# A change to a kernel

A Trainium2 kernel in raw Bass. Each change is traced through the code before it is run; then its result is given, and at the end why.

## The inputs

From the reference program:

~~~python
D_MODEL = 1024
BATCH = 1
SEQ = 512
DEPTH = 1
F32 = jnp.float32
EPS = 1e-6
MEM_LEN = 256
GRID_W = 64
CONV_W = 3
ML_HEADS = 4
ML_HEAD_DIM = 128
ML_WIDTH = ML_HEADS * ML_HEAD_DIM
ML_CHUNK = 64
NA_HEADS = 8
NA_HEAD_DIM = 64
NA_WIDTH = NA_HEADS * NA_HEAD_DIM
NA_WIN_ROWS_MAX = 8
NA_WIN_COLS = 16
XA_HEADS = 4
XA_HEAD_DIM = 128
XA_WIDTH = XA_HEADS * XA_HEAD_DIM
N_BRANCHES = 3
D_FF = 2816
IN_SPLITS = (ML_WIDTH, ML_WIDTH, ML_WIDTH, ML_WIDTH, 4 * ML_HEADS, 3 * NA_WIDTH, XA_WIDTH, N_BRANCHES * D_MODEL)
IN_WIDTH = sum(IN_SPLITS)
NEG_INIT = -1e30
DEPTH_2 = 2
N_A = DEPTH_2 // 2
N_B = DEPTH_2 - N_A
N_HEADS = 16
HEAD_DIM = D_MODEL // N_HEADS
Q_BLOCK = 128
_drawn_inputs = setup_inputs
def setup_inputs(seed=0):
    out = dict(first_inputs(seed))
    for name, value in second_inputs(seed + 1).items():
        if name != "x":
            out[name + "_2"] = value
    return out
def setup_inputs(seed=0):
    import zlib
    import numpy as np
    out = dict(_drawn_inputs(seed))
    spreads = {}
    factors = {'b_ml_igate': 8.0,
     'b_ml_conv': 7.156,
     'ml_norm_g': 2.826,
     'na_rpb': 5.397,
     'mem_norm_g': 8.0,
     'b_merge_gate': 8.0,
     'b_ffn_conv': 4.186,
     'attn_norm_2': 3.394,
     'ffn_norm_2': 5.395,
     'kv_norm_2': 28.728,
     'k_norm_2': 32.707,
     'q_norm_2': 27.253}
    for name, (base, spread) in spreads.items():
        noise = np.random.default_rng([zlib.crc32(name.encode()), seed]).standard_normal(out[name].shape)
        drawn = base * np.exp(spread * noise) if base else spread * noise
        out[name] = __import__('jax').numpy.asarray(drawn.astype(out[name].dtype))
    for name, factor in factors.items():
        out[name] = (out[name] * factor).astype(out[name].dtype)
    return out
~~~

## The kernel

This version passes the check below. Parts that the changes do not touch are left out, as marked.

~~~python
import numpy as np
import concourse.bass as bass
from concourse import mybir
F32 = mybir.dt.float32
F32R = mybir.dt.float32r
ALU = mybir.AluOpType
ACT = mybir.ActivationFunctionType
AX = mybir.AxisListType
P = 128
D = 1024
KB = D // P
S = 512
# ... lines 13 to 17 left out
NSLOT = 4
LO_PARTS = 4
UW = KB * P
# ... lines 21 to 102 left out
    if _prev is not None and _prev[0] in ("memv", "nav", "mlv"):
# ... lines 104 to 117 left out
U, O = {}, {}
_u, _o = NATT, NL1
for _n, _nu, _no in (("merge", len(MRG), len(MRG)), ("out", 8, 8), ("up0", 44, 44), ("down0", 24, 8), ("ain", 24, 24),
                     ("aout", 8, 8), ("up1", 44, 44), ("down1", 24, 8), ("f", 1, 1), ("fv", 8, 0), ("fa", 24, 0)):
    U[_n], O[_n] = _u, _o
    _u, _o = _u + _nu, _o + _no
FA_L = 5
FA_LAST = FA_PAIRS - 1
FA_USE = {p: {n: j for j, n in enumerate(("q", "g", "qs", "k", "ks") if p == FA_LAST
                                         else ("k", "q", "ks", "g", "qs"))} for p in range(FA_PAIRS)}
FA_UNITS = [("q", "g", "k") if p == FA_LAST else ("k", "q", "g") for p in range(FA_PAIRS)]
FA_SLOTS = 3 * FA_PAIRS
FA_PARTS = (((3, 0),), ((2, 0),), ((1, 0), (0, 2 * P)))
FA_N = (4 * P, 3 * P, 3 * P)
FA_G = len(FA_PARTS)
FA_STEPS = FA_G * FA_PAIRS
LATE_KEYS = (("mlk", 1), ("mlk", 2), ("mlk", 3))
def fa_step(n):
    return n - 4 if 4 <= n < FA_STEPS + 4 else None
_o = O["fa"] + FA_L * FA_PAIRS
for _n, _nu, _no in (("bout", 8, 8), ("up2", 44, 44), ("down2", 24, 8)):
    U[_n], O[_n] = _u, _o
    _u, _o = _u + _nu, _o + _no
# ... lines 141 to 147 stand in the diff
EARLY_F = 6
assert len(KINDS) == FB and KINDS.endswith("WP")
PARTS = {"P": ("p0", "p1", "p2", "p3"), "W": ("11", "12", "s1", "22", "s2", "s4", "s3")}
MAKE = {"P": ("p0", "p1", "p2", "p3"), "W": ("22", "11", "12", "s1", "s2", "s4", "s3")}
ENDS = {"p1": 1, "s4": 1, "p3": 2, "s3": 2}
RAW_AT = {"p0": (0, 0), "p1": (0, 1), "p2": (1, 0), "p3": (1, 1), "11": (0, 0), "12": (0, 1), "22": (1, 1),
          "s1": (1, 1), "s2": (0, 0), "s4": (0, 1), "s3": (1, 0)}
POS, BEFORE = {}, [0]
for _m in range(PAIR0, FB):
    for _q in PARTS[KINDS[_m]]:
        POS[_m, _q] = len(POS)
    BEFORE.append(BEFORE[-1] + len(PARTS[KINDS[_m]]) - 2)
SKIP = -len(POS) % (2 * NSLOT)
POS = {_k: _p + SKIP for _k, _p in POS.items()}
AT_POS = {_p: _k for _k, _p in POS.items()}
SPL = {"x": 0, "mem": 8, "out": 16, "down0": 24, "aout": 32, "down1": 40, "bout": 48}
NORM = {"x": 0, "mem": 1, "out": 2, "down0": 3, "aout": 4, "down1": 5, "bout": 6}
def two_blocks(nc, A, out):
    line = 512
    top = [(nc.sbuf_base + 63) // 64 * 64]
# ... lines 168 to 186 left out
    XH = fixed("XH", [P, KB, S], F32R)
    XL = fixed("XL", [P, KB, S], F32R)
    RAW = fixed("RAW", [P, NSLOT, UW])
    WH = fixed("WH", [P, NSLOT, UW], F32R)
    WL = fixed("WL", [P, NSLOT, UW], F32R)
    R = fixed("R", [P, S])
    RM = fixed("RM", [P, M])
    SS = fixed("SS", [P, S])
    at_sq = top[0]
    SQ = fixed("SQ", [P, S])
# ... lines 197 to 257 left out
    AH, AL = AHL[:, :, 0, :], AHL[:, :, 1, :]
# ... lines 259 to 274 left out
    XD = at("XD", 28, [P, 4, HK, HM])
    TL = at("TL", 28, [P, 4, HK, HM], F32R)
    TH = at("TH", 12, [P, 4, HK, HM], F32R)
    FIRST, RUN, MID = SQ[:, 0:HM], SQ[:, HM:S], SS[:, 0:HM]
    bank = [nc.alloc_psum_tensor(f"bank{b}", [P, S], F32) for b in range(8)]
    LB = bank[0:2]
    SB = bank[2:4]
    TRB = bank[4:6]
    OB = bank[6:8]
    NB = bank[7]
    UA, UU = bank[7], bank[6]
    WP = {1: bank[2][:, 0:HM], 2: bank[3][:, 0:HM], 5: bank[4][:, 0:HM], 4: bank[5][:, 0:HM],
          6: bank[4][:, HM:S], 3: bank[2][:, HM:S], 7: bank[3][:, HM:S]}
    gates_d = nc.dram_tensor("gates_scratch", [1, 64, S], F32, kind="Internal").ap()
    fc_d = nc.dram_tensor("forget_scratch", [16, S], F32, kind="Internal").ap()
    sem = nc.alloc_semaphore
    raw_full = [sem(f"raw_full{s}") for s in range(NSLOT)]
    hi_ready, lo_ready, unit_done = sem("hi_ready"), sem("lo_ready"), sem("unit_done")
    lin_free = sem("lin_free")
    first_lo = [sem("first_lo0"), sem("first_lo1")]
    par_ready = sem("par_ready")
    steady = sem("steady")
    par_rest = sem("par_rest")
    x_in, par_in, mem_in, consts, masks = [sem(f"x_in{h}") for h in range(4)], sem("par_in"), [sem(f"mem_in{h}") for h in range(2)], sem("consts"), sem("masks")
    sq_ready, split_ready, parted = sem("sq_ready"), sem("split_ready"), sem("parted")
    xh_ready, x_sum = sem("xh_ready"), sem("x_sum")
    fin_sum = sem("fin_sum")
    norm_sum, r_ready = sem("norm_sum"), sem("r_ready")
    epi_done, half_act, v_src, v_ready = sem("epi_done"), sem("half_act"), sem("v_src"), sem("v_ready")
    extra_full = sem("extra_full")
    vn_in = [sem("vn_in0"), sem("vn_in1")]
    s_full, s_read, mx_ready, p_exp, p_ready = (sem(n) for n in ("s_full", "s_read", "mx_ready", "p_exp", "p_ready"))
    t_full, t_out, pv_done, o_free = sem("t_full"), sem("t_out"), sem("pv_done"), sem("o_free")
    bias_in = [sem("bias_in0"), sem("bias_in1")]
    bias_ready = sem("bias_ready")
    gate_dve, gate_act, gates_out, ue_in = sem("gate_dve"), sem("gate_act"), sem("gates_out"), sem("ue_in")
    gate_low = sem("gate_low")
    e_ready, ms_full, ms_read, mp_ready, mpv_done, nd_free = (
        sem(n) for n in ("e_ready", "ms_full", "ms_read", "mp_ready", "mpv_done", "nd_free"))
    kt_full, ks_ready, es_arg, es_ready, qe_ready, st_full, c_ready = (
        sem(n) for n in ("kt_full", "ks_ready", "es_arg", "es_ready", "qe_ready", "st_full", "c_ready"))
    h_ready, h_rs, y_arg, y_done = (sem(n) for n in ("h_ready", "h_rs", "y_arg", "y_done"))
    yh_ready, yl_ready = sem("yh_ready"), sem("yl_ready")
    mg_arg, mg_act, mrg, mrg_hi, mrg_lo = (sem(n) for n in ("mg_arg", "mg_act", "mrg", "mrg_hi", "mrg_lo"))
    conv_ready, glu_ready, ff_ready, ffh_ready, ffl_ready = (
        sem(n) for n in ("conv_ready", "glu_ready", "ff_ready", "ffh_ready", "ffl_ready"))
    a_ready, ah_ready, al_ready = sem("a_ready"), sem("ah_ready"), sem("al_ready")
    fgate_dve, fgate_act, fc_out = sem("fgate_dve"), sem("fgate_act"), sem("fc_out")
    cb_in = [sem("cb_in0"), sem("cb_in1")]
    q_raw, q_sq, q_lo, q_sum, q_rs, fg_ready = (
        sem(n) for n in ("q_raw", "q_sq", "q_lo", "q_sum", "q_rs", "fg_ready"))
    col_sum, v_full, f_v, f_g, f_epi = (sem(n) for n in ("col_sum", "v_full", "f_v", "f_g", "f_epi"))
    fs_full, fs_read, fp_exp, fp_ready, ft_full, ft_out, fpv, fo_free, fy = (
        sem(n) for n in ("fs_full", "fs_read", "fp_exp", "fp_ready", "ft_full", "ft_out", "fpv", "fo_free",
                         "fy"))
    f_mask = sem("f_mask")
    oh_ready, ol_ready, bout_read = sem("oh_ready"), sem("ol_ready"), sem("bout_read")
# ... lines 332 to 337 stand in the diff
        return slice(2 * (g % 2) + j, 2 * (g % 2) + j + 1)
    def half_of(t, g, j):
        return t[:, j, M * (g % 2):M * (g % 2) + M]
    HBANK = [bank[4][:, 0:3 * (P + 1)].rearrange("p (q e) -> p q e", e=P + 1),
             bank[5][:, 0:3 * (P + 1)].rearrange("p (q e) -> p q e", e=P + 1),
             bank[6][:, 0:2 * (P + 1)].rearrange("p (q e) -> p q e", e=P + 1)]
    def h_place(d, q):
        return (d, q) if q < 3 else (2, d)
    def h_den(d, q):
        return 3 * d + q if q < 3 else 6 + d
    def mixer_bank(o):
        return {LEV[("nav", 0)]: bank[6], LEV[("xq", 0)]: bank[4]}.get(o, LB[o % 2])
    def width(u):
        j = u - U["merge"]
        return UW // 2 if 0 <= j < len(MRG) and MRG[j][0] == "br" else UW
    def blk(t, n):
        return t[:, bass.ds(n, 1), :].rearrange("p o s -> p (o s)")
    def quarter(t, s, h):
        return t[:, s, h * UW // 2:(h + 1) * UW // 2]
    def made(of_quarter, of_unit, l, m, q, order=MAKE):
        if q in ENDS:
            return of_unit, U[f"up{l}"] + 2 * m + ENDS[q]
        names = [n for n in order[KINDS[m]] if n not in ENDS]
        return of_quarter, l * BEFORE[-1] + BEFORE[m - PAIR0] + names.index(q) + 1
    def used(l, m, q):
        return made(w_used, unit_done, l, m, q, PARTS)
    def used_before(l, m, q):
        p = POS[m, q] - 2 * NSLOT
        while p >= 0 and p not in AT_POS:
            p -= 2 * NSLOT
        if p < 0:
            return unit_done, U[f"up{l}"] + 2 * PAIR0 + p // 2 + 1
        return used(l, *AT_POS[p])
    def tile_at(l, m, q):
        p = POS[m, q]
        return (U[f"up{l}"] + p // 2) % NSLOT, p % 2
# ... lines 374 to 379 stand in the diff
        return ("k", "q")[s] if p < FA_LAST else ("q", "k")[s]
    def f_head(p, s):
        return (FK if f_name(p, s) == "k" else FQ)[:, p % 2, :]
    def f_bank(p, use):
        return LB[(O["fa"] + FA_L * p + FA_USE[p][use]) % 2]
    BOUT = [bank[7], LB[O["bout"] % 2], LB[(O["bout"] + 1) % 2], bank[2], bank[3], bank[4], bank[5], bank[6]]
    def fa_slots(slot):
        for n in range(FA_SLOTS):
            slot(n // 3, n % 3, fa_step(n))
    block = nc.Block()
    block.__enter__()
    @block.sync
    def _(sp):
        def load(u0, j, i, per, src, width):
            s = (u0 + j) % NSLOT
            if u0 + j >= NSLOT:
                sp.wait_ge(lo_ready, i * per + (u0 + j - NSLOT + 1))
            sp.dma_start(RAW[:, s, 0:width], src).then_inc(raw_full[s], 16)
        def stream(name, w, iters, per):
# ... lines 399 to 468 left out
        for n in range(KB):
            sp.wait_ge(lin_free, O["down2"] + n + 3)
# ... lines 471 to 473 left out
    def _(pool):
        def lo(u0, j, i, per):
# ... lines 476 to 478 left out
            for c in range(parts):
                w = slice(c * UW // LO_PARTS, (c + 1) * UW // LO_PARTS)
                last = nc.gpsimd.tensor_tensor(WL[:, s, w], RAW[:, s, w], WH[:, s, w].bitcast(F32), ALU.subtract)
# ... lines 482 to 484 left out
        def lo_forget():
            s = U["f"] % NSLOT
            pool.wait_ge(hi_ready, U["f"] + 1)
            raw, w = (t[:, s, :].rearrange("p (k c) -> p k c", c=P) for t in (RAW, WH))
            nc.gpsimd.tensor_tensor(w[:, :, 32:48], raw[:, :, 0:16], w[:, :, 0:16].bitcast(F32), ALU.subtract)\
                .then_inc(lo_ready, 1)
        def lo_gate(u):
            s = u % NSLOT
            pool.wait_ge(hi_ready, u + 1)
            raw, w = (t[:, s, :].rearrange("p (n c) -> p n c", c=32) for t in (RAW, WH))
# ... lines 495 to 503 left out
        def low_quarter(l, m, q):
            (s, h), (s_raw, h_raw) = tile_at(l, m, q), raw_at(l, m, q)
            pool.wait_ge(*made(w_hi, hi_ready, l, m, q))
            for c in range(2):
                w = slice(h * UW // 2 + c * 2 * P, h * UW // 2 + (c + 1) * 2 * P)
                r = slice(h_raw * UW // 2 + c * 2 * P, h_raw * UW // 2 + (c + 1) * 2 * P)
                last = nc.gpsimd.tensor_tensor(WL[:, s, w], RAW[:, s_raw, r], WH[:, s, w].bitcast(F32), ALU.subtract)
            last.then_inc(made(w_lo, lo_ready, l, m, q)[0], 1)
        def up_lows(name, l):
            for j in range(2 * PAIR0):
                lo(U[name], j, 0, 0)
            for m in range(PAIR0, FB):
                for q in MAKE[KINDS[m]]:
# ... lines 517 to 584 left out
        def lo_parted(n):
            s = (U["bout"] + n) % NSLOT
            pool.wait_ge(hi_ready, U["bout"] + n + 1)
            for w in [slice(c * 2 * P, min((c + 1) * 2 * P, KEND)) for c in range(LO_PARTS)]:
                nc.gpsimd.tensor_tensor(WL[:, s, w], RAW[:, s, w], WH[:, s, w].bitcast(F32), ALU.subtract)
# ... lines 590 to 601 left out
    def _(act):
        A_ = nc.scalar.activation
        def hi(u0, j, i, per):
            if not isinstance(i, int) or u0 + j + i * per < NUNITS:
# ... lines 606 to 610 left out
                A_(WH[:, s, w], RAW[:, s, w], ACT.Copy).then_inc(hi_ready, 1)
# ... lines 612 to 651 left out
        for t, (un, st) in enumerate(SLOTS):
# ... lines 653 to 703 left out
            for ts in lagging(st, 1):
                g = SIDX[ts]
                for j in range(2):
# ... lines 707 to 709 left out
                    A_(half_of(PT, g, j), TRB[j][:, 0:M], ACT.Copy).then_inc(t_out, 1)
            for n in MEM_SPLIT.get(t, ()):
                mem_split(n)
            for n in YH_SLOT.get(st, ()):
                if n < 8:
# ... lines 715 to 718 left out
                    A_(YH[n][:], Y[:, n, :], ACT.Copy).then_inc(yh_ready, 1)
# ... lines 720 to 723 left out
            if 1 in finishing(st):
# ... lines 725 to 734 left out
                for q in range(TB):
                    last = A_(HQ[:, q, :], HQ[:, q, :], ACT.Copy, scale=HS[:, q:q + 1])
# ... lines 737 to 769 left out
        for j, (kind, n, b) in enumerate(MRG):
# ... lines 771 to 776 left out
            elif b == 2:
                act.wait_ge(mrg, n + 1)
                A_(GH[n][:], TA[:], ACT.Copy).then_inc(mrg_hi, 1)
        def residual(name, iters, per, outs, gain, last=False, unrolled=None, have=0):
            def body(i, at_end, after=None):
                for j in range(per):
# ... lines 783 to 786 left out
                    if (j + 1) % (per // outs) == 0:
                        n = j // (per // outs)
                        nn = i * outs + n
                        if not last:
                            act.wait_ge(lin_free, i * outs + (O[name] + n + 3))
# ... lines 792 to 799 left out
            else:
# ... lines 801 to 807 left out
                if name == "down0":
                    act.preload_act_table_set(LN_EXP)
                    act.wait_ge(fin_sum, 1)
                    A_(TD[:], bank[6][:], ACT.Ln, scale=1.0 / D, bias=EPSC[:, 1:2])
# ... lines 812 to 819 left out
        def up(name, l, gain, fn):
            def part(n):
                act.wait_ge(conv_ready, FB * l + n + 1)
                if FB * l + n:
                    act.wait_ge(ff_ready, FB * l + n)
                A_(TD[:], TC[:], fn).then_inc(glu_ready, 1)
            def f_high(n):
                act.wait_ge(ff_ready, FB * l + n + 1)
                A_(FH[:, n, :], FR[:, n, :], ACT.Copy).then_inc(ffh_ready, 1)
            def diff_hi(c, t):
                act.wait_ge(x_diff, 4 * l + c + 1)
                A_(TH[:, t, :, :], XD[:, t, :, :], ACT.Copy).then_inc(xd_hi, 1)
            def whole(u):
                hi(u, 0, 0, 0)
            def hi_quarter(m, q):
                (s, h), (s_raw, h_raw) = tile_at(l, m, q), raw_at(l, m, q)
                if q in ("p0", "p2", "11", "22"):
                    u = U[name] + 2 * m + RAW_AT[q][0]
                    act.wait_ge(raw_full[u % NSLOT], 16 * (u // NSLOT + 1))
                elif q in SUMS:
                    act.wait_ge(w_sum, 4 * wino_index(l, m) + SUMS.index(q) + 1)
                act.wait_ge(*used_before(l, m, q))
# ... lines 842 to 848 stand in the diff
                A_(XG[:, k, :], X[:, k, :], ACT.Identity, scale=col(gain, k)).then_inc(xg_ready, 1)
            part(0)
            whole(u0 + 4)
            whole(u0 + 5)
            diff_hi(0, 0)
            diff_hi(1, 2)
            part(1)
            whole(u0 + 6)
            whole(u0 + 7)
            diff_hi(2, 1)
            diff_hi(3, 3)
            part(2)
            early = 0
            for x in range(PAIR0 - 1, FB - 1):
                m = x + 1
                make = MAKE[KINDS[m]]
                for q in make[0:3] if KINDS[m] == "W" else make[0:2]:
                    hi_quarter(m, q)
                if KINDS[x - 1] == "W":
                    part(x - 1)
                if KINDS[x] == "W":
                    first_copy(x)
                for q in make[3:5] if KINDS[m] == "W" else make[2:4]:
# ... lines 872 to 874 left out
                if KINDS[x] == "P":
# ... lines 876 to 896 left out
        up("up0", 0, "fg0", ACT.Gelu_apprx_tanh)
        residual("down0", 2, 12, 4, "ag0")
        with act.Fori(0, 2) as i:
            for n in range(4):
# ... lines 901 to 903 left out
                A_(blk(AH, i * 4 + n), TA[:], ACT.Copy).then_inc(ah_ready, 1)
        residual("aout", 2, 4, 4, "fg1")
        up("up1", 1, "fg1", ACT.Silu)
# ... lines 907 to 921 left out
        def o_split(n):
# ... lines 923 to 925 left out
            A_(AH[:, n, :], FY[:, n, :], ACT.Copy).then_inc(oh_ready, 1)
        def hi_parted(n):
# ... lines 928 to 932 left out
            A_(WH[:, s, 0:KEND], RAW[:, s, 0:KEND], ACT.Copy)
            A_(WEH[:, n, :], RAW[:, s, KEND:UW], ACT.Copy).then_inc(hi_ready, 1)
        def hi_behind(n):
# ... lines 936 to 938 left out
            A_(WH[:, s, :], RAW[:, s, :], ACT.Copy).then_inc(hi_ready, 1)
# ... lines 940 to 968 left out
        def turned(pp, g):
            c = FA_G * pp + g
            for j in range(2):
# ... lines 972 to 974 left out
                A_(FP[:, j, 0:FA_N[g]], TRB[j][:, 0:FA_N[g]], ACT.Copy).then_inc(ft_out, 1)
        def values_out(h):
            for t in range(TB):
# ... lines 978 to 981 left out
                A_(FV[:, 4 * h:4 * h + 4, t, :], bank[2 + t][:].rearrange("p (n c) -> p n c", c=P), ACT.Copy,
                   scale=RC[:, 2 * t:2 * t + 1]).then_inc(f_v, 1)
        act.wait_ge(col_sum, 1)
        A_(RC[:], bank[6][:, 0:2 * TB], ACT.Ln, scale=1.0 / D, bias=EPSC[:, 0:1])
# ... lines 986 to 1039 left out
        up("up2", 2, "fg2", ACT.Silu)
        residual("down2", 2, 12, 4, None, last=True)
    @block.vector
    def _(dve):
        v = nc.vector
        def split(src, n, name, g, h, l, width=S, acc=SS):
            c = SPL[name] + n
            dve.wait_ge(sq_ready, c + 1)
            v.tensor_tensor(acc[:, 0:width], acc[:, 0:width], (SQ, TE)[c % 2][:, 0:width], ALU.add)
# ... lines 1049 to 1051 left out
        dve.sem_inc(lin_free, 2)
# ... lines 1053 to 1061 left out
        def x_add(n):
            dve.wait_ge(sq_ready, n + 1)
            v.tensor_tensor(SS[:], SS[:], SB[n % 2][:], ALU.add).then_inc(x_sum, 1)
# ... lines 1065 to 1084 left out
        def read_lin(ev, out_, in1, scalar=None):
# ... lines 1086 to 1089 left out
            if scalar is None:
                v.tensor_tensor(out_, in0, in1, ALU.mult).then_inc(lin_free, 1)
            else:
                v.scalar_tensor_tensor(out=out_, in0=in0, scalar=scalar, in1=in1, op0=ALU.mult,
                                       op1=ALU.mult).then_inc(lin_free, 1)
        def conv3(c, taps, n, bias, off):
            mid = 0 - off
            w = [col(x, n) for x in taps]
            if bias is not None:
                v.tensor_scalar(TC[:], c[:], w[mid], col(bias, n), ALU.mult, ALU.add)
# ... lines 1100 to 1102 left out
            for k in range(3):
# ... lines 1104 to 1107 left out
                if d < 0:
                    last = v.scalar_tensor_tensor(out=TC[:, -d:S], in0=c[:, 0:S + d], scalar=w[k],
                                                  in1=TC[:, -d:S], op0=ALU.mult, op1=ALU.add)
                else:
                    last = v.scalar_tensor_tensor(out=TC[:, 0:S - d], in0=c[:, d:S], scalar=w[k],
                                                  in1=TC[:, 0:S - d], op0=ALU.mult, op1=ALU.add)
            return last
        MC = 0.25 * 128 ** -0.5
        def half_done(kind, n, count):
            dve.wait_ge(y_arg, count)
            v.scalar_tensor_tensor(out=(Q if kind == "mlq" else K)[:, n % 2, :], in0=TA[:], scalar=1.0,
                                   in1=TC[:], op0=ALU.add, op1=ALU.mult)
        def head_out(h):
# ... lines 1121 to 1136 left out
            for q in range(TB):
                b, n = h_place(1, q)
                c = h_den(1, q)
                last = v.scalar_tensor_tensor(out=HQ[:, q, :], in0=HBANK[b][:, n, 0:P], scalar=ND[:, c:c + 1],
                                              in1=HQ[:, q, :], op0=ALU.mult, op1=ALU.add)
            last.then_inc(nd_free, 1)
            dve.drain().then_inc(h_ready, 1)
        def ml_factors(h):
# ... lines 1145 to 1147 left out
            v.tensor_tensor(e[:, 0:n], a[:, P - 1:n * P:P], UT[:, 0:n, h], ALU.add)
            v.tensor_tensor(e[:, n:2 * n], b[:, P:n * P + 1:P], UT[:, 1:TB, 32 + h], ALU.add)
# ... lines 1150 to 1152 left out
        def ml_diagonal(h):
# ... lines 1154 to 1156 left out
            for d in range(2):
                for n in range(TB - 1):
                    c = n + d
                    i = (TB - 1) * d + n
                    last = v.tensor_scalar(KS[:, d, n, :], bank[3][:, c * P:(c + 1) * P], e[:, i:i + 1], None, ALU.mult)
# ... lines 1162 to 1164 left out
            for d in range(2):
                last = v.scalar_tensor_tensor(out=DG[:, d, :], in0=bank[2][:], scalar=MC, in1=DG[:, d, :],
# ... lines 1167 to 1173 left out
        def ml_state(h):
# ... lines 1175 to 1185 left out
            v.tensor_copy(CT[:, 0, 0, :], bank[7][:, 0:P + 1])
            v.tensor_copy(CT[:, 1, n - 1, :], bank[3][:, (n - 1) * (P + 1):n * (P + 1)])
            for i in range(1, n):
                dve.drain()
                v.scalar_tensor_tensor(out=CT[:, 0, i, :], in0=CT[:, 0, i - 1, :], scalar=e[:, 2 * n + i - 1:2 * n + i],
                                       in1=bank[7][:, i * (P + 1):(i + 1) * (P + 1)], op0=ALU.mult, op1=ALU.add)
                j = n - 1 - i
                last = v.scalar_tensor_tensor(out=CT[:, 1, j, :], in0=CT[:, 1, j + 1, :],
                                              scalar=e[:, 3 * n - 1 + j:3 * n + j],
                                              in1=bank[3][:, j * (P + 1):(j + 1) * (P + 1)], op0=ALU.mult, op1=ALU.add)
# ... lines 1196 to 1200 left out
        def branch(gates, b, bank_):
            v.scalar_tensor_tensor(out=gates[b], in0=gates[b], scalar=1.0, in1=bank_[:], op0=ALU.add, op1=ALU.mult)\
                .then_inc(lin_free, 1)
            dve.drain()
            if b == 1:
                v.tensor_tensor(gates[0], gates[0], gates[1], ALU.add)
# ... lines 1207 to 1209 left out
        for t, (un, st) in enumerate(SLOTS):
            if st and st[0] in ("xa", "na"):
# ... lines 1212 to 1214 left out
                for j in range(2):
# ... lines 1216 to 1222 left out
                    v.tensor_tensor_reduce(out=half_of(SX, g, j), in0=SB[j][:, 0:M], in1=b, scale=1.0, scalar=NEG,
                                           op0=ALU.add, op1=ALU.max, accum_out=MX[:, turn_of(g, j)])\
# ... lines 1225 to 1264 left out
            if t == GATE_T + 4:
# ... lines 1266 to 1271 left out
                v.tensor_tensor(GU[:, 1, :], GT[:, 2, :], GU[:, 0, :], ALU.add).then_inc(gate_dve, 1)
# ... lines 1273 to 1312 left out
            for e in EXTRA[t]:
                extras += 1
                dve.wait_ge(extra_full, extras)
                b = LB[LEV[e] % 2]
                if e[0] == "ht":
                    v.scalar_tensor_tensor(out=Y[:, 8 + e[1], :], in0=SO[:, e[1] % 2, :], scalar=1.0, in1=b[:],
                                           op0=ALU.add, op1=ALU.mult).then_inc(lin_free, 1)
# ... lines 1320 to 1332 left out
                if kind == "gate":
                    v.tensor_scalar(d, b, -1.0, None, ALU.mult).then_inc(lin_free, 1)
                else:
                    v.tensor_copy(d, b).then_inc(lin_free, 1)
                dve.drain().then_inc(v_ready, 1)
            if t == GATE_T + 1:
                dve.wait_ge(gate_low, 64)
                v.scalar_tensor_tensor(out=TA[:], in0=TA[:], scalar=col("gb"), in1=SS[:], op0=ALU.add, op1=ALU.add)
# ... lines 1341 to 1345 left out
            if t == GATE_T + 3:
# ... lines 1347 to 1350 left out
                v.tensor_tensor_scan(GT[0:32, 2, :], TE[0:32, :], GT[0:32, 1, :], 0.0, ALU.mult, ALU.add)
                v.tensor_tensor_scan(GT[32:64, 2, ::-1], TE[32:64, :], GT[32:64, 1, ::-1], 0.0, ALU.mult,
                                     ALU.add)
# ... lines 1354 to 1358 left out
        for j, (kind, n, b) in enumerate(MRG):
            gates = [EG[(3 * n + c) % EARLY][:] for c in range(3)]
            bank_ = LB[(O["merge"] + j) % 2]
            dve.wait_ge(unit_done, U["merge"] + j + 1)
            if kind == "mg":
                done += 1
                v.tensor_tensor(TA[:], bank_[:], R[:], ALU.mult).then_inc(lin_free, 1)
# ... lines 1366 to 1369 left out
            if b == 2:
                v.tensor_tensor(gates[0], gates[0], gates[2], ALU.add)
# ... lines 1372 to 1376 left out
        def residual(name, iters, per, outs, gain, last=False, unrolled=None, banks=None):
# ... lines 1378 to 1381 left out
            def body(i):
                for n in range(outs):
# ... lines 1384 to 1387 left out
                    b = banks[nn] if banks else LB[(O[name] + n) % 2]
                    v.tensor_tensor(blk(X, nn), blk(X, nn), b[:], ALU.add).then_inc(lin_free, 1)
                    if not last:
                        dve.drain()
                        dve.wait_ge(sq_ready, i * outs + (SPL[name] + n + 1))
                        v.tensor_tensor(SS[:], SS[:], SQ[:], ALU.add)
                        if name == "down0":
                            v.tensor_tensor(TC[:], TC[:], TE[:], ALU.add)
# ... lines 1396 to 1411 left out
        def up(name, l, off, taps, bias):
            banks = LB[O[name] % 2], LB[(O[name] + 1) % 2]
            def first_out(n):
                dve.wait_ge(unit_done, U[name] + 2 * n + 1)
                v.tensor_tensor(UA[:], banks[0][:], R[:], ALU.mult).then_inc(lin_free, 1)
                dve.drain()
                conv3(UA, taps, n, bias, off).then_inc(conv_ready, 1)
            def glu(n):
                dve.wait_ge(glu_ready, FB * l + n + 1)
                v.tensor_tensor(FR[:, n, :], UU[:], TD[:], ALU.mult).then_inc(ff_ready, 1)
                dve.drain()
            def second_out(n):
                dve.wait_ge(unit_done, U[name] + 2 * n + 2)
                v.tensor_tensor(UU[:], banks[1][:], R[:], ALU.mult).then_inc(lin_free, 1)
# ... lines 1426 to 1436 left out
            b11, b12 = XG[:, 0:HK, 0:HM], XG[:, 0:HK, HM:S]
            b21, b22 = XG[:, HK:KB, 0:HM], XG[:, HK:KB, HM:S]
            first_out(0)
            dve.wait_ge(xg_ready, KB * l + HK)
# ... lines 1441 to 1449 left out
            diff_lo(1, 2)
            second_out(1)
            first_out(2)
            diff_lo(2, 1)
            diff_lo(3, 3)
            second_out(2)
            def weight_sums(m):
                w = wino_index(l, m)
                a11, a12, a21, a22 = (quarter(RAW, *raw_at(l, m, q)) for q in ("11", "12", "s3", "22"))
                dve.wait_ge(*made(w_lo, lo_ready, l, m, "22"))
                v.tensor_tensor(a22, a21, a22, ALU.add).then_inc(w_sum, 1)
                dve.wait_ge(*made(w_lo, lo_ready, l, m, "11"))
                dve.drain()
                v.tensor_tensor(a21, a11, a21, ALU.subtract).then_inc(w_sum, 1)
                dve.drain()
                v.tensor_tensor(a11, a22, a11, ALU.subtract).then_inc(w_sum, 1)
                dve.wait_ge(*made(w_lo, lo_ready, l, m, "12"))
                dve.drain()
                v.tensor_tensor(a12, a12, a11, ALU.subtract).then_inc(w_sum, 1)
# ... lines 1469 to 1492 stand in the diff
            early = 0
            for x in range(PAIR0 - 1, FB - 1):
                if KINDS[x - 1] == "W":
                    pair_second(x - 1)
                if KINDS[x + 1] == "W":
                    weight_sums(x + 1)
                if KINDS[x - 1] == "W":
                    glu(x - 1)
                if KINDS[x] == "W":
                    pair_first(x)
                    continue
                first_out(x)
                second_out(x)
                if x >= FB + 1 - 2 * EARLY_F and early < EARLY_F:
                    f_low(early)
                    early += 1
            m = FB - 2
            pair_second(m)
            glu(m)
# ... lines 1512 to 1521 left out
        up("up0", 0, -1, ("fc00", "fc01", "fc02"), "fb0")
        residual("down0", 2, 12, 4, "ag0")
        with dve.Fori(0, 2) as i:
            for n in range(4):
                for r, dst in enumerate((TE, TD, TA)):
                    j = 3 * n + r
                    dve.wait_ge(unit_done, i * 12 + (U["ain"] + j + 1))
                    v.tensor_tensor(dst[:], LB[(O["ain"] + j) % 2][:], SS[:], ALU.mult).then_inc(lin_free, 1)
# ... lines 1530 to 1542 left out
        up("up1", 1, -2, ("fc10", "fc11", "fc12"), None)
# ... lines 1544 to 1555 left out
        v.tensor_tensor(FC[:, 2, :], LB[O["f"] % 2][32:48, :], R[32:48, :], ALU.mult)
        v.tensor_tensor(FC[:, 1, :], LB[O["f"] % 2][0:16, :], R[0:16, :], ALU.mult).then_inc(lin_free, 1)
        dve.drain()
        v.tensor_tensor(FC[:, 1, :], FC[:, 1, :], FC[:, 2, :], ALU.add)
        other_split(KB - 1)
        dve.drain()
        v.tensor_scalar(FC[:, 1, :], FC[:, 1, :], col("bf", 0, slice(0, 16)), None, ALU.add)
# ... lines 1563 to 1575 left out
        def raw_head(p, s, j):
            dve.wait_ge(unit_done, U["fa"] + 3 * p + j + 1)
            v.tensor_tensor(f_head(p, s), f_bank(p, f_name(p, s))[:], R[:], ALU.mult).then_inc(lin_free, 1)
# ... lines 1579 to 1582 left out
        def head_sums(p, s):
            dve.wait_ge(q_rs, 2 * p + s + 1)
            n = f_name(p, s)
            v.scalar_tensor_tensor(out=SS[:], in0=f_bank(p, n + "s")[:], scalar=64 * EPS, in1=TD[:],
                                   op0=ALU.add, op1=ALU.mult).then_inc(lin_free, 1)
# ... lines 1588 to 1590 left out
        def head_done(p, s):
# ... lines 1592 to 1595 left out
            v.scalar_tensor_tensor(out=head, in0=SS[:], scalar=1.5, in1=head, op0=ALU.add, op1=ALU.mult)\
                .then_inc(f_epi, 1)
        def mins(pp, g):
            c = FA_G * pp + g
            dve.wait_ge(f_mask, c + 1)
            for j in range(2):
# ... lines 1602 to 1604 left out
                for n, (t, o) in enumerate(FA_PARTS[g]):
                    w = slice(o, o + P * (t + 1))
                    bias = CB[:, pp % 2, j, 0:P * (t + 1)] if t else CD[:, pp % 2, j, :]
                    last = v.tensor_tensor_reduce(out=FX[:, j, w], in0=SB[j][:, w], in1=bias, scale=1.0, scalar=-NEG,
                                                  op0=ALU.add, op1=ALU.min,
# ... lines 1610 to 1622 left out
        def gate_in(p, j):
            dve.wait_ge(unit_done, U["fa"] + 3 * p + j + 1)
            v.tensor_tensor(FG[:, p % 3, :], f_bank(p, "g")[:], R[:], ALU.mult).then_inc(lin_free, 1)
# ... lines 1626 to 1628 left out
        def slot(p, s, c):
# ... lines 1630 to 1655 left out
            if p == 0 and s == 0:
# ... lines 1657 to 1659 left out
                v.tensor_tensor_scan(FC[:, 1, :], TE[0:16, :], FC[:, 0, :], 0.0, ALU.mult, ALU.add)\
# ... lines 1661 to 1679 left out
        up("up2", 2, -2, ("fc20", "fc21", "fc22"), None)
        residual("down2", 2, 12, 4, None, last=True)
    @block.tensor
    def _(pe):
        mm = nc.tensor.matmul
        def unit(u0, j, i, per, kc, xh, xl, k0, dst, start=True, stop=True, width=S, ready=None, halfway=None):
            s = (u0 + j) % NSLOT
            pe.wait_ge(lo_ready, i * per + (u0 + j + 1))
            for k in range(kc):
# ... lines 1689 to 1693 left out
                if isinstance(xh, list):
                    a, b = xh[k0 + k][:, 0:width], xl[k0 + k][:, 0:width]
                else:
                    a, b = xh[:, k0 + k, 0:width], xl[:, k0 + k, 0:width]
                mm(dst[:, 0:width], WH[:, s, w], a, start=start and k == 0, stop=False)
                mm(dst[:, 0:width], WH[:, s, w], b, start=False, stop=False)
                last = mm(dst[:, 0:width], WL[:, s, w], a, start=False, stop=stop and k == kc - 1)
            last.then_inc(unit_done, 1)
        def norm(name, src, width, total):
# ... lines 1703 to 1708 left out
            if name == "down0":
                mm(bank[6][:], ONES[:], TC[:], start=True, stop=True).then_inc(fin_sum, 1)
# ... lines 1711 to 1745 left out
        def turn_extra(e):
            o = LEV[e]
            pe.wait_ge(lin_free, o + 1)
            if e[0] == "ht":
                pe.wait_ge(h_rs, e[1] + 1)
                for k in range(TB):
                    last = nc.tensor.transpose(LB[o % 2][:, P * k:P * (k + 1)], HQ[:, k, :], IDN[:])
            elif e[1] in ("gate", "thr"):
# ... lines 1754 to 1758 left out
                for k in range(TB):
                    last = nc.tensor.transpose(LB[o % 2][:, 64 * k:64 * k + 64], row[:, P * k:P * (k + 1)],
                                               IDN[0:64, 0:64])
            else:
                pe.wait_ge(v_src, VSRC[e[1:]] + 1)
                for k in range(MB if e[1] == "memv" else TB):
                    last = nc.tensor.transpose(LB[o % 2][:, P * k:P * (k + 1)], TC[:, P * k:P * (k + 1)], IDN[:])
# ... lines 1766 to 1777 left out
        def ml_scores(h):
# ... lines 1779 to 1783 left out
            for q in range(TB):
                w = slice(P * q, P * (q + 1))
                last = mm(bank[2][:, w], K[:, h % 2, w], Q[:, h % 2, w], start=True, stop=True)
# ... lines 1787 to 1789 left out
            for q in range(TB):
                w = slice(P * q, P * (q + 1))
                last = nc.tensor.transpose(bank[3][:, w], K[:, h % 2, w], IDN[:])
            last.then_inc(kt_full, 1)
        def ml_sums(h):
# ... lines 1795 to 1798 left out
            for d in range(2):
                for n in range(TB - 1):
                    last = mm(bank[(7, 3)[d]][:, n * (P + 1):(n + 1) * (P + 1)], KS[:, d, n, :], V[:, h % 2, n + d, :],
# ... lines 1802 to 1823 left out
        def gate_unit(u, dst):
            pe.wait_ge(lo_ready, u + 1)
            for k in range(KB):
                w = slice(k * P, (k + 1) * P)
                mm(dst[:], WH[:, u % NSLOT, w], XH[:, k, :], start=k == 0, stop=False)
                last = mm(dst[:], WH[:, u % NSLOT, w], XL[:, k, :], start=False, stop=k == KB - 1)
            last.then_inc(unit_done, 1)
        for t, (un, st) in enumerate(SLOTS):
# ... lines 1832 to 1857 left out
            if un:
                o = LEV[un]
                if un not in (("nav", 0), ("xq", 0)):
                    pe.wait_ge(lin_free, o + 1)
                if un == ("memk", 0):
                    norm("mem", TD[:, 0:M], M, SPL["mem"] + KB)
                if t == 0:
                    for n, (tt, part, ks) in enumerate(START_ORDER):
# ... lines 1866 to 1868 left out
                        for k in ks:
                            w = slice(k * P, (k + 1) * P)
                            ends = n == START_LAST[tt] and k == KB - 1
                            if part == "h":
                                pe.wait_ge(xh_ready, k + 1)
                                last = mm(bb[:], WH[:, tt, w], XH[:, k, :], start=k == 0, stop=False)
                            elif part == "l":
                                pe.wait_ge(split_ready, k + 1)
                                last = mm(bb[:], WH[:, tt, w], XL[:, k, :], start=False, stop=ends)
                            else:
# ... lines 1879 to 1882 left out
                                last = mm(bb[:], WL[:, tt, w], XH[:, k, :], start=False, stop=ends)
# ... lines 1884 to 1889 left out
                elif t < 5:
                    b = mixer_bank(o)
                    pe.wait_ge(hi_ready, t + 1)
                    for k in range(KB):
                        w = slice(k * P, (k + 1) * P)
                        mm(b[:], WH[:, t % NSLOT, w], XH[:, k, :], start=k == 0, stop=False)
                        mm(b[:], WH[:, t % NSLOT, w], XL[:, k, :], start=False, stop=False)
                    pe.wait_ge(lo_ready, t + 1)
                    for k in range(KB):
                        last = mm(b[:], WL[:, t % NSLOT, k * P:(k + 1) * P], XH[:, k, :], start=False, stop=k == KB - 1)
                    last.then_inc(unit_done, 1)
                elif un[0] in ("memk", "memv"):
                    unit(0, UIDX[un], 0, 0, KB, MH, ML, 0, LB[o % 2], width=M)
                elif un[0] == "gate":
                    gate_unit(UIDX[un], LB[o % 2])
# ... lines 1905 to 1911 left out
        for j, (kind, n, b) in enumerate(MRG):
            pe.wait_ge(lin_free, O["merge"] + j + 1)
            if kind == "mg":
                unit(U["merge"], j, 0, 0, KB, XH, XL, 0, LB[(O["merge"] + j) % 2])
            else:
                ready = (None if n else (yl_ready, 4 * b) if b < 2 else (mrg_lo, 0))
                unit(U["merge"], j, 0, 0, 4, YH, YL, 4 * b, LB[(O["merge"] + j) % 2], ready=ready)
        def linear(name, iters, per, xh, xl, ready, norm_of=None, halfway=None, two=0, wino_of=None):
            def part(j, k0, k1):
                s = (U[name] + j) % NSLOT
                bank_ = LB[(O[name] + j) % 2]
                if k0 == 0:
                    pe.wait_ge(lin_free, O[name] + j + 1)
                    pe.wait_ge(lo_ready, U[name] + j + 1)
                for k in range(k0, k1):
                    pe.wait_ge(ready[0], ready[1] + k + 1)
                    w = slice(k * P, (k + 1) * P)
                    a, b = (xh[k][:], xl[k][:]) if isinstance(xh, list) else (xh[:, k, :], xl[:, k, :])
                    mm(bank_[:], WH[:, s, w], a, start=k == 0, stop=False)
                    mm(bank_[:], WH[:, s, w], b, start=False, stop=False)
                    last = mm(bank_[:], WL[:, s, w], a, start=False, stop=k == KB - 1)
# ... lines 1933 to 1941 left out
            def body(i, first):
                if first and two:
                    two_units()
                for j in range(2 if first and two else 0, per):
                    pe.wait_ge(lin_free, i * per + (O[name] + j + 1))
                    if first and j == 0:
                        unit(U[name], j, i, per, KB, xh, xl, 0, LB[O[name] % 2], ready=ready,
# ... lines 1949 to 1951 left out
                    else:
                        unit(U[name], j, i, per, KB, xh, xl, 0, LB[(O[name] + j) % 2])
# ... lines 1954 to 1959 left out
            for m in range(PAIR0, FB):
                (wino if KINDS[m] == "W" else pair)(name, wino_of, m)
        def pair(name, l, m):
            for j in range(2):
                pe.wait_ge(lin_free, O[name] + 2 * m + j + 1)
                bank_ = LB[(O[name] + j) % 2]
                for h in range(2):
                    q = PARTS["P"][2 * j + h]
                    s, half = tile_at(l, m, q)
                    pe.wait_ge(*made(w_lo, lo_ready, l, m, q))
                    for k in range(HK):
                        c = slice(half * UW // 2 + k * P, half * UW // 2 + (k + 1) * P)
                        kk = HK * h + k
                        mm(bank_[:], WH[:, s, c], XH[:, kk, :], start=kk == 0, stop=False)
                        mm(bank_[:], WH[:, s, c], XL[:, kk, :], start=False, stop=False)
                        last = mm(bank_[:], WL[:, s, c], XH[:, kk, :], start=False, stop=kk == KB - 1)
                    last.then_inc(used(l, m, q)[0], 1)
        def wino(name, l, m):
            o = O[name] + 2 * m
            def product(n, q, xh, xl):
                s, h = tile_at(l, m, q)
# ... lines 1981 to 1993 stand in the diff
            if follows:
                pe.wait_ge(lin_free, o + 2)
            product(5, "s1", TH[:, 0, :, :], TL[:, 0, :, :])
            product(4, "22", TH[:, 3, :, :], TL[:, 3, :, :])
            product(6, "s2", TH[:, 1, :, :], TL[:, 1, :, :])
            pe.wait_ge(w_copy, wino_index(l, m) + 1)
            product(3, "s4", XH[:, HK:KB, HM:S], XL[:, HK:KB, HM:S])
            pe.wait_ge(lin_free, o + 3)
            product(7, "s3", TH[:, 2, :, :], TL[:, 2, :, :])
        def down(name, l):
            with pe.Fori(0, 2) as i:
                for j in range(12):
                    if j % 3 == 0:
                        pe.wait_ge(lin_free, i * 4 + (O[name] + j // 3 + 1))
                    k0 = sum(DOWN_KC[:j % 3])
                    unit(U[name], j, i, 12, DOWN_KC[j % 3], FH, FL, k0, LB[(O[name] + j // 3) % 2],
                         start=j % 3 == 0, stop=j % 3 == 2, ready=(ffl_ready, FB * l + k0) if j < 3 else None)
        def after(name):
            return (split_ready, SPL[name])
        linear("out", 2, 4, GH, GL, (mrg_lo, 4), two=KB - 1)
# ... lines 2014 to 2019 left out
        def forget_unit():
# ... lines 2021 to 2023 left out
            for k in range(KB):
                pe.wait_ge(ready, have + k + 1)
                w = slice(k * P, k * P + 48)
                mm(LB[O["f"] % 2][0:48, :], WH[:, s, w], XH[:, k, :], start=k == 0, stop=False)
                last = mm(LB[O["f"] % 2][0:48, :], WH[:, s, w], XL[:, k, :], start=False, stop=k == KB - 1)
            last.then_inc(unit_done, 1)
        def value_blocks(h, u, blocks):
# ... lines 2031 to 2033 left out
            for t in blocks:
                if h and u == 0:
                    pe.wait_ge(f_v, t + 1)
                for kk in range(2):
# ... lines 2038 to 2040 left out
                    mm(bank[2 + t][:], a, WH[:, slot, w], start=k == 0, stop=False)
                    mm(bank[2 + t][:], b, WH[:, slot, w], start=False, stop=False)
                    last = mm(bank[2 + t][:], a, WL[:, slot, w], start=False, stop=k == KB - 1)
# ... lines 2044 to 2049 left out
        pe.wait_ge(lin_free, O["f"] + 1)
# ... lines 2051 to 2090 left out
        def f_unit(p, s):
            use = FA_UNITS[p][s]
            pe.wait_ge(lin_free, O["fa"] + FA_L * p + FA_USE[p][use] + 1)
            xh, xl = (XH, XL) if use == "k" else (AH, AL)
            unit(U["fa"], 3 * p + s, 0, 0, KB, xh, xl, 0, f_bank(p, use),
                 ready=(al_ready, KB) if p == 0 and s == 1 else None)
        def f_sums(p, s):
            use = f_name(p, s) + "s"
            pe.wait_ge(lin_free, O["fa"] + FA_L * p + FA_USE[p][use] + 1)
# ... lines 2100 to 2103 left out
        def bout(n, k0, k1):
# ... lines 2105 to 2107 left out
            for k in range(k0, k1):
# ... lines 2109 to 2111 left out
                mm(BOUT[n][:], WH[:, slot, w], AH[:, k, :], start=k == 0, stop=False)
                mm(BOUT[n][:], WH[:, slot, w], AL[:, k, :], start=False, stop=False)
                last = mm(BOUT[n][:], WL[:, slot, w], AH[:, k, :], start=False, stop=k == KB - 1)
# ... lines 2115 to 2127 left out
        for t in range(TB):
            last = mm(bank[6][:, 2 * t:2 * t + 2], SS[:, t * P:(t + 1) * P], ONES[:, 0:2], start=True, stop=True)
# ... lines 2130 to 2152 left out
        pe.wait_ge(lin_free, O["bout"] + 1)
# ... lines 2154 to 2156 left out
        pe.wait_ge(lin_free, O["bout"] + 2)
# ... lines 2158 to 2260 left out
~~~

## The check

Each version is built for the chip and then run in the instruction-level simulator with its race detector on. The run must end, and the outputs must be finite and agree with the reference within bounds. A version can fail by a data race, a semaphore race, a deadlock, NaN or inf, wrong values, a read of memory that it has not written, or a refusal by the build. The simulator fills memory that was never written with NaN and refuses most reads of bytes that still belong to an earlier tile.

## Change 1, to the kernel above

~~~diff
--- before.py
+++ after.py
@@ -141,7 +141,7 @@
 NUNITS = _u
 HALF = ("mlq", "mlk", "mlo", "mg")
 PAIR0 = 4
-KINDS = "PPPPWPWPWPWPWPWPWPWPWP"
+KINDS = "PPPPWWPWWPWWPWWPWWPWWP"
 NWINO = KINDS.count("W")
 HM = S // 2
 HK = KB // 2
@@ -332,6 +332,7 @@
     out_done = sem("out_done")
     xg_ready, x_diff, xd_hi, xd_lo = sem("xg_ready"), sem("x_diff"), sem("xd_hi"), sem("xd_lo")
     w_hi, w_lo, w_sum, w_used, w_copy = sem("w_hi"), sem("w_lo"), sem("w_sum"), sem("w_used"), sem("w_copy")
+    w_read = sem("w_read")
     def col(name, n=0, rows=slice(0, P)):
         return PAR[rows, bass.ds(COL[name] + n, 1)]
     def turn_of(g, j):
@@ -374,6 +375,12 @@
     def raw_at(l, m, q):
         j, h = RAW_AT[q]
         return (U[f"up{l}"] + 2 * m + j) % NSLOT, h
+    def sums_in(l, m):
+        if KINDS[m - 1] != "W":
+            return WP
+        b = LB[(O[f"up{l}"] + 1) % 2]
+        return {1: b[:, 0:HM], 3: b[:, HM:S], 2: bank[2][:, 0:HM], 7: bank[2][:, HM:S], 5: bank[3][:, 0:HM],
+                6: bank[3][:, HM:S], 4: bank[5][:, 0:HM]}
     def wino_index(l, m):
         return NWINO * l + KINDS[:m].count("W")
     def f_name(p, s):
@@ -842,7 +849,7 @@
                 A_(quarter(WH, s, h), quarter(RAW, s_raw, h_raw), ACT.Copy).then_inc(made(w_hi, hi_ready, l, m, q)[0], 1)
             def first_copy(m):
                 act.wait_ge(*used(l, m, "11"))
-                A_(FIRST, WP[1], ACT.Copy).then_inc(w_copy, 1)
+                A_(FIRST, sums_in(l, m)[1], ACT.Copy).then_inc(w_copy, 1)
             u0 = U[name]
             whole(u0 + 3)
             for k in range(KB):
@@ -1469,24 +1476,24 @@
             def pair_first(m):
                 dve.wait_ge(w_copy, wino_index(l, m) + 1)
                 dve.wait_ge(*used(l, m, "12"))
-                v.tensor_tensor(UA[:, 0:HM], WP[2], FIRST, ALU.add).then_inc(lin_free, 1)
+                v.tensor_tensor(UA[:, 0:HM], sums_in(l, m)[2], FIRST, ALU.add).then_inc(lin_free, 1)
                 dve.wait_ge(*used(l, m, "s2"))
-                v.tensor_tensor(RUN, WP[6], FIRST, ALU.add)
-                dve.drain()
-                v.tensor_tensor(MID, WP[5], RUN, ALU.add)
+                v.tensor_tensor(RUN, sums_in(l, m)[6], FIRST, ALU.add)
+                dve.drain()
+                v.tensor_tensor(MID, sums_in(l, m)[5], RUN, ALU.add)
                 dve.wait_ge(*used(l, m, "s4"))
                 dve.drain()
-                v.tensor_tensor(UA[:, HM:S], WP[3], MID, ALU.add)
+                v.tensor_tensor(UA[:, HM:S], sums_in(l, m)[3], MID, ALU.add).then_inc(w_read, 1)
                 dve.drain()
                 v.tensor_tensor(UA[:], UA[:], R[:], ALU.mult)
                 dve.drain()
                 conv3(UA, taps, m, bias, off).then_inc(conv_ready, 1)
             def pair_second(m):
                 dve.wait_ge(unit_done, U[name] + 2 * m + 2)
-                v.tensor_tensor(RUN, WP[7], RUN, ALU.add)
-                dve.drain()
-                v.tensor_tensor(UU[:, 0:HM], WP[4], RUN, ALU.add)
-                v.tensor_tensor(UU[:, HM:S], WP[5], RUN, ALU.add).then_inc(lin_free, 1)
+                v.tensor_tensor(RUN, sums_in(l, m)[7], RUN, ALU.add)
+                dve.drain()
+                v.tensor_tensor(UU[:, 0:HM], sums_in(l, m)[4], RUN, ALU.add)
+                v.tensor_tensor(UU[:, HM:S], sums_in(l, m)[5], RUN, ALU.add).then_inc(lin_free, 1)
                 dve.drain()
                 v.tensor_tensor(UU[:], UU[:], R[:], ALU.mult)
                 dve.drain()
@@ -1981,13 +1988,16 @@
                 pe.wait_ge(*made(w_lo, lo_ready, l, m, q))
                 for k in range(HK):
                     c = slice(h * UW // 2 + k * P, h * UW // 2 + (k + 1) * P)
-                    mm(WP[n], WH[:, s, c], xh[:, k, :], start=k == 0, stop=False)
-                    mm(WP[n], WH[:, s, c], xl[:, k, :], start=False, stop=False)
-                    last = mm(WP[n], WL[:, s, c], xh[:, k, :], start=False, stop=k == HK - 1)
+                    mm(to[n], WH[:, s, c], xh[:, k, :], start=k == 0, stop=False)
+                    mm(to[n], WH[:, s, c], xl[:, k, :], start=False, stop=False)
+                    last = mm(to[n], WL[:, s, c], xh[:, k, :], start=False, stop=k == HK - 1)
                 last.then_inc(used(l, m, q)[0], 1)
+            to = sums_in(l, m)
             follows = KINDS[m - 1] == "W"
             pe.wait_ge(lin_free, o + 1 if follows else o)
             product(1, "11", XH[:, 0:HK, 0:HM], XL[:, 0:HK, 0:HM])
+            if follows:
+                pe.wait_ge(w_read, wino_index(l, m))
             product(2, "12", XH[:, HK:KB, 0:HM], XL[:, HK:KB, 0:HM])
             if "W" not in KINDS[:m]:
                 pe.wait_ge(xd_lo, 4 * l + 4)
~~~

### Trace

1. Hunks in order.
- `KINDS` becomes four P, then WWP six times.
- New semaphore `w_read`.
- New `sums_in`: a W that follows a W puts its sums in b = `LB[(O+1)%2]` (1, 3), bank 2 (2, 7), bank 3 (5, 6) and bank 5 (4).
- `first_copy` reads `sums_in(l, m)[1]`.
- `pair_first` and `pair_second` read through `sums_in`; the read of sum 3 increments `w_read`.
- `product` writes `to[n]`, and a following W waits on `w_read` before product 2.

2. Constants. The string has 4+18 = 22 letters and ends in "WP", so the assert holds. W stands at 4,5,7,8,...,19,20; `NWINO` is 12. There are 12·7 + 6·4 = 108 positions, and `SKIP` = -108 mod 8 = 4. Pair 4 takes 4..10, pair 5 takes 11..17, pair 6 takes 18..21, pair 7 starts at 22, and the end is 111. `BEFORE` adds 5 for W and 2 for P, matching the `w_hi` and `w_used` counts.

3. Do the ring ends meet the whole units? Position 4 gives p = -4, so `unit_done` U+8-2+1 = U+7: unit 6, slot 2, right. Position 8 steps to 0 (absent), then -8, giving U+5: unit 4, slot 0, right. At the far end, positions 104,105 (pair 20 "22","s2") share slot U%4 with the next unit U+44. Reuse after U+41 means "s4" of pair 20, issued after both. Matmuls complete in program order, so this end closes.

4. PSUM, pair 4 then 5. Pair 4 holds 1,3 in bank 2, 2,7 in bank 3, 5,6 in bank 4 and 4 in bank 5. Pair 5's product 1 writes b after `lin_free` o+1. With the initial 2, that means outputs through o-2, so pair 3's reads of b (o-3) are done. Product 2 enters bank 2 while `pair_first(4)` may still read sum 3 there. `pe.wait_ge(w_read, wino_index(l, m))` asks 1 for pair 5 (layer 0), the increment of exactly that read; sum 1 was copied before it under `w_copy`. Products 5, 4 and 6 enter banks 3 and 5 after `lin_free` o+2, incremented by the last read in `pair_second(4)`. No overlap remains.

5. Inside pair 5. `first_copy` reads b low; product 3 writes b high after `w_copy`. The vector engine reads bank 2 low; product 7 writes bank 2 high after `lin_free` o+3, the increment on that read. Sums 6 and 5 in bank 3 are read after "s2", while the tensor engine goes only to b and bank 2. Do the shared banks break accumulation? The Trainium skill's PSUM page says a start clears the bits of the whole bank, not its data; each earlier group in the bank is already finished, so nothing is lost.

6. Pairs 6 and 7. P at 6 writes `LB[O%2]` first, not b, then b after `lin_free` o'+2, which includes `pair_second(5)`. Pair 7 waits `lin_free` o, again through `pair_second(5)`, so banks 2 to 5 are free. The last group 19,20,21 has the same relative order.

7. `FIRST`: can `first_copy(5)` overwrite it while `pair_first(4)` computes `RUN`? Product 1 of pair 5 needs only the first add of pair 4, so the PE chain does not cover it. The ScalarE order does: at x=5, `part(x - 1)` is issued first and waits `conv_ready` ≥ 5, the end of `pair_first(4)`. That queue is strict FIFO, so the copy starts after those reads. `RUN` and `MID` are reused on one engine with `drain()` between; `TC` is held by `glu(4)` and `TD` by `ff_ready`.

8. Deadlock at x=4. ScalarE hi "22" of pair 5 is position 14, so it waits for 6, (4,"s1"); "11" waits U+6; "12" waits (4,"11"). None needs the vector engine, so `weight_sums(5)`, issued before `pair_first(4)`, can finish. `first_copy(4)` then gives `w_copy`. "s1" waits (4,"12") and "s2" waits (4,"22"); both complete. The highs of "s4" and "s3" lie in left-out lines; their tiles wait for (4,"s2") and (4,"s4"), and the `w_copy` that (4,"s4") waits for is already given.

9. x=5: p0 of pair 6 (18) waits (4,"s3"), needing the first add of `pair_first(4)`; p1 waits (5,"11"), needing the same. p2 and p3 wait (5,"12") and (5,"s1"), needing `w_read` and `pair_second(4)`, both free of those highs. x=6: "22" of pair 7 (25) waits (5,"s3"), which needs the first add of `pair_first(5)`; `w_copy` for it came at x=5. "s2", "s4", "s3" wait p0, p1, p2 of pair 6. x=7: "11" of pair 8 (29) waits p3 of pair 6, and "22" waits (7,"s1"). At the start, x=3, "22" of pair 4 (position 7) waits U+8; unit 7 needs outputs only through `second_out(2)`, issued before the loop. No cycle appears.

10. RAW. Unit U+2m+j reloads after `lo_ready` of pair m-2's same unit, whose last low is "s4" or "s3", after all four weight sums. Two W in a row use different slot pairs. `w_sum` runs four per W in vector order, matching `wino_index`.

11. Tail. x=20 runs `pair_second(19)`, `glu(19)`, `pair_first(20)`; the lines after the loop take pair 20. With `x >= 11` on P only, `early` rises at 12, 15, 18 to 3, where the old string gave 5 (11,13,15,17,19). The old count also fell short of `EARLY_F`, so the remainder is served after the loop. Whether that code counts from `early` is in left-out lines and stays open.

12. Semaphores and values: `w_read` has one incrementer, only rises and is waited by ≥. Operands stay F32 PSUM with one PSUM input per vector op. Three more Winograd pairs add a little rounding only.

13. Weighing: the riskiest new access is product 2 of a following W into bank 2, closed by the `w_read` wait; next is `FIRST`, closed by `part(x - 1)`. The remaining doubt is the unseen tail with `early`. The forecast is a pass.

Verdict before the run: it passes the check (chance of passing: 79 in 100).

### Result

The version passed the check. It also gave the right result on a Trainium2 chip.

## Why change 1 passed

A near version failed with a data race:

~~~text
PsumBankConflict: PSUM bank conflict (core 0): DVE READ(bank2) and the earlier PE WRITE(bank2) both use PSUM bank 2, partitions 0-31, and nothing orders them: the earlier instruction is PE instruction #2750 and engine DVE is only synchronized with PE instructions through #2730.
Prior Instruction I-15467 :  PE Matmult out=[dt.float32@bank2_set:[[512, 128], [1, 256]]] in=[dt.float32r@XL_61_set+1024:[[4096, 128], [1, 256]], dt.float32r@WH_63_set+2816:[[4096, 128], [1, 128]]] start_tensor_calc=False stop_tensor_calc=False tile_size=(128, 128) tile_position=(0, 0) 
[cut]
~~~

From that version to this one (the hunks that bear on the fault; 2 others are left out):

~~~diff
--- before.py
+++ after.py
@@ -333,4 +333,5 @@
     xg_ready, x_diff, xd_hi, xd_lo = sem("xg_ready"), sem("x_diff"), sem("xd_hi"), sem("xd_lo")
     w_hi, w_lo, w_sum, w_used, w_copy = sem("w_hi"), sem("w_lo"), sem("w_sum"), sem("w_used"), sem("w_copy")
+    w_read = sem("w_read")
     def col(name, n=0, rows=slice(0, P)):
         return PAR[rows, bass.ds(COL[name] + n, 1)]
@@ -375,4 +376,10 @@
         j, h = RAW_AT[q]
         return (U[f"up{l}"] + 2 * m + j) % NSLOT, h
+    def sums_in(l, m):
+        if KINDS[m - 1] != "W":
+            return WP
+        b = LB[(O[f"up{l}"] + 1) % 2]
+        return {1: b[:, 0:HM], 3: b[:, HM:S], 2: bank[2][:, 0:HM], 7: bank[2][:, HM:S], 5: bank[3][:, 0:HM],
+                6: bank[3][:, HM:S], 4: bank[5][:, 0:HM]}
     def wino_index(l, m):
         return NWINO * l + KINDS[:m].count("W")
@@ -1470,12 +1477,12 @@
                 dve.wait_ge(w_copy, wino_index(l, m) + 1)
                 dve.wait_ge(*used(l, m, "12"))
-                v.tensor_tensor(UA[:, 0:HM], WP[2], FIRST, ALU.add).then_inc(lin_free, 1)
+                v.tensor_tensor(UA[:, 0:HM], sums_in(l, m)[2], FIRST, ALU.add).then_inc(lin_free, 1)
                 dve.wait_ge(*used(l, m, "s2"))
-                v.tensor_tensor(RUN, WP[6], FIRST, ALU.add)
-                dve.drain()
-                v.tensor_tensor(MID, WP[5], RUN, ALU.add)
+                v.tensor_tensor(RUN, sums_in(l, m)[6], FIRST, ALU.add)
+                dve.drain()
+                v.tensor_tensor(MID, sums_in(l, m)[5], RUN, ALU.add)
                 dve.wait_ge(*used(l, m, "s4"))
                 dve.drain()
-                v.tensor_tensor(UA[:, HM:S], WP[3], MID, ALU.add)
+                v.tensor_tensor(UA[:, HM:S], sums_in(l, m)[3], MID, ALU.add).then_inc(w_read, 1)
                 dve.drain()
                 v.tensor_tensor(UA[:], UA[:], R[:], ALU.mult)
@@ -1982,11 +1989,14 @@
                 for k in range(HK):
                     c = slice(h * UW // 2 + k * P, h * UW // 2 + (k + 1) * P)
-                    mm(WP[n], WH[:, s, c], xh[:, k, :], start=k == 0, stop=False)
-                    mm(WP[n], WH[:, s, c], xl[:, k, :], start=False, stop=False)
-                    last = mm(WP[n], WL[:, s, c], xh[:, k, :], start=False, stop=k == HK - 1)
+                    mm(to[n], WH[:, s, c], xh[:, k, :], start=k == 0, stop=False)
+                    mm(to[n], WH[:, s, c], xl[:, k, :], start=False, stop=False)
+                    last = mm(to[n], WL[:, s, c], xh[:, k, :], start=False, stop=k == HK - 1)
                 last.then_inc(used(l, m, q)[0], 1)
+            to = sums_in(l, m)
             follows = KINDS[m - 1] == "W"
             pe.wait_ge(lin_free, o + 1 if follows else o)
             product(1, "11", XH[:, 0:HK, 0:HM], XL[:, 0:HK, 0:HM])
+            if follows:
+                pe.wait_ge(w_read, wino_index(l, m))
             product(2, "12", XH[:, HK:KB, 0:HM], XL[:, HK:KB, 0:HM])
             if "W" not in KINDS[:m]:
~~~

The weak point is a W pair right after a W pair, such as 4 then 5. Before its first product, PE waits only `lin_free` ≥ o+1. With the initial 2, that covers the first add of `pair_first` of the earlier pair, not its later read of sum 3 in bank 2.

In the near version product 1 wrote `WP[1]`, also bank 2. Its message shows this: the write is `bank2` columns 0 to 255, its input `XL+1024` is k=2 with columns from 0, and `WH+2816` = 2·1024 + 512 + 2·128 is an upper half tile, where "11" lies only in a W that follows a W. The DVE read is `WP[3]`, by elimination: it is the only DVE read of bank 2 in this loop, though the message does not print that instruction. The counts agree: the named write is the 8th of the 12 matmuls of product 1, so #2730 falls at the end of the earlier pair's "s4", the product that DVE waits for just before it reads `WP[3]`.

This version sends sums 1 and 3 to b through `sums_in`. The next entry to bank 2, product 2, sits behind `pe.wait_ge(w_read, wino_index(l, m))`, which the sum 3 read increments.

The rule is in the message and on the Trainium skill's PSUM page: two engines must not touch one bank and quadrant at once, even at disjoint columns. Keeping the new products in WP without `w_read` is what the near run shows to fail.

The trace in hindsight. The forecast was right. Step 4 decided it: `w_read` ≥ 1 for pair 5 is the increment on pair 4's sum 3 read, and b is free after `lin_free` o+1, which covers outputs through o-2. Recounted, the 108 positions, `SKIP` 4, the tile waits of steps 3, 8 and 9, and the 3 against 5 early trips all stand.

No step's conclusion is false. One reason in step 8 is too strong: "None needs the vector engine" does not hold for (4,"s1"), whose weights come from `weight_sums(4)` and whose product waits for `xd_lo`; that vector work is issued before `weight_sums(5)`, so no cycle follows.

Step 11 left the tail after the loop open and guessed that it serves the remainder; the passing run settles that. Step 8 rested on left-out lines for the highs of "s4" and "s3". Step 10 relies on the order in `SUMS`, which is not printed, and step 3 on the unprinted wait in `hi`.

To carry over. When two units that share PSUM banks are made to run back to back, list each late read of the first unit and check that the second unit's first write to that bank, at any columns, is ordered after that read, for example by a wait for that read's own increment or one on a later read of the same engine; an earlier one does not cover it.
